# Order of the low-part splits of the transposed LN1 output on VectorE, and the waits of the first query-projection unit on TensorE

A Trainium2 kernel in raw Bass, reviewed for correctness before it was run.

## The reference

~~~python
import jax, jax.numpy as jnp
from jax import lax
import numpy as np
D_MODEL = 2048
BATCH = 1
SEQ = 256
DEPTH = 1
D_MIX = D_MODEL
D_CONF = D_MIX // 2
D_SC = D_MIX - D_CONF
CONF_KERNEL = 31
SC_KERNEL = 3
D_IN_PROJ = 2 * D_CONF + 3 * D_SC
PEER_HEADS = 8
N_KEYS = 128
N_EXPERTS = N_KEYS * N_KEYS
D_KEY = 256
D_HALF = D_KEY // 2
TOPK_HALF = 16
TOPK = 16
TOKEN_BLOCK = 128
LN_EPS = 1e-5
DEEPNORM_ALPHA = (2.0 * DEPTH) ** 0.25
DEEPNORM_BETA = (8.0 * DEPTH) ** -0.25
kernel_name = 'hybrid_conformer_shortconv_peer_layer'
def layer_norm(x, g, b):
    xf = x.astype(jnp.float32)
    mu = jnp.mean(xf, axis=-1, keepdims=True)
    var = jnp.mean(jnp.square(xf - mu), axis=-1, keepdims=True)
    y = (xf - mu) * lax.rsqrt(var + LN_EPS) * g.astype(jnp.float32) + b.astype(jnp.float32)
    return y.astype(x.dtype)
def causal_depthwise_conv(x, w, b):
    k, c = w.shape
    y = lax.conv_general_dilated(
        x, w[:, None, :].astype(x.dtype), window_strides=(1,), padding=[(k - 1, 0)],
        dimension_numbers=('NWC', 'WIO', 'NWC'), feature_group_count=c)
    return y + b
def peer_block(x_tok, w_q, sub_keys, peer_u, peer_v):
    t = x_tok.shape[0]
    q = (x_tok @ w_q).reshape(t, PEER_HEADS, 2, D_HALF)
    s = jnp.einsum('thpc,hpnc->thpn', q, sub_keys).astype(jnp.float32)
    s1, i1 = lax.top_k(s[:, :, 0], TOPK_HALF)
    s2, i2 = lax.top_k(s[:, :, 1], TOPK_HALF)
    cand = (s1[..., :, None] + s2[..., None, :]).reshape(t, PEER_HEADS, TOPK_HALF * TOPK_HALF)
    top_s, ci = lax.top_k(cand, TOPK)
    e1 = jnp.take_along_axis(i1, ci // TOPK_HALF, axis=-1)
    e2 = jnp.take_along_axis(i2, ci % TOPK_HALF, axis=-1)
    experts = e1 * N_KEYS + e2
    g = jax.nn.softmax(top_s, axis=-1)
    u_sel = peer_u[experts]
    act = jax.nn.gelu(jnp.einsum('td,thkd->thk', x_tok, u_sel), approximate=False)
    coef = act * g.astype(act.dtype)
    v_sel = peer_v[experts]
    return jnp.einsum('thk,thkd->td', coef, v_sel)
def setup_inputs(seed: int = 0) -> dict:
    key = jax.random.key(seed)
    ks = jax.random.split(key, 20)
    f32 = jnp.float32
    L = DEPTH
    def nrm(k, shape, scale):
        return jax.random.normal(k, shape, f32) * scale
    return {
        'x': jax.random.normal(ks[0], (BATCH, SEQ, D_MODEL), f32),
        'w_in': nrm(ks[1], (L, D_MODEL, D_IN_PROJ), D_MODEL ** -0.5),
        'b_in': nrm(ks[2], (L, D_IN_PROJ), 0.02),
        'conf_conv_w': nrm(ks[3], (L, CONF_KERNEL, D_CONF), CONF_KERNEL ** -0.5),
        'conf_conv_b': nrm(ks[4], (L, D_CONF), 0.02),
        'conf_ln_g': 1.0 + nrm(ks[5], (L, D_CONF), 0.02),
        'conf_ln_b': nrm(ks[6], (L, D_CONF), 0.02),
        'sc_conv_w': nrm(ks[7], (L, SC_KERNEL, D_SC), SC_KERNEL ** -0.5),
        'sc_conv_b': nrm(ks[8], (L, D_SC), 0.02),
        'w_out': nrm(ks[9], (L, D_MIX, D_MODEL), D_MIX ** -0.5 * DEEPNORM_BETA),
        'b_out': nrm(ks[10], (L, D_MODEL), 0.02),
        'ln1_g': 1.0 + nrm(ks[11], (L, D_MODEL), 0.02),
        'ln1_b': nrm(ks[12], (L, D_MODEL), 0.02),
        'w_q': nrm(ks[13], (L, D_MODEL, PEER_HEADS * D_KEY), D_MODEL ** -0.5),
        'sub_keys': nrm(ks[14], (L, PEER_HEADS, 2, N_KEYS, D_HALF), D_HALF ** -0.5),
        'peer_u': nrm(ks[15], (L, N_EXPERTS, D_MODEL), D_MODEL ** -0.5),
        'peer_v': nrm(ks[16], (L, N_EXPERTS, D_MODEL), DEEPNORM_BETA),
        'ln2_g': 1.0 + nrm(ks[17], (L, D_MODEL), 0.02),
        'ln2_b': nrm(ks[18], (L, D_MODEL), 0.02),
    }
def reference(x, w_in, b_in, conf_conv_w, conf_conv_b, conf_ln_g, conf_ln_b,
              sc_conv_w, sc_conv_b, w_out, b_out, ln1_g, ln1_b,
              w_q, sub_keys, peer_u, peer_v, ln2_g, ln2_b):
    splits = [D_CONF, 2 * D_CONF, 2 * D_CONF + D_SC, 2 * D_CONF + 2 * D_SC]
    for l in range(DEPTH):
        h = x @ w_in[l] + b_in[l]
        a_val, a_gate, sc_b, sc_c, sc_h = jnp.split(h, splits, axis=-1)
        a = a_val * jax.nn.sigmoid(a_gate)
        a = causal_depthwise_conv(a, conf_conv_w[l], conf_conv_b[l])
        a = jax.nn.silu(layer_norm(a, conf_ln_g[l], conf_ln_b[l]))
        s = sc_b * causal_depthwise_conv(sc_c * sc_h, sc_conv_w[l], sc_conv_b[l])
        y = jnp.concatenate([a, s], axis=-1) @ w_out[l] + b_out[l]
        x = layer_norm(DEEPNORM_ALPHA * x + y, ln1_g[l], ln1_b[l])
        x_blocks = x.reshape(-1, TOKEN_BLOCK, D_MODEL)
        wq_l, sk_l, u_l, v_l = w_q[l], sub_keys[l], peer_u[l], peer_v[l]
        f = lax.map(lambda xb: peer_block(xb, wq_l, sk_l, u_l, v_l), x_blocks)
        f = f.reshape(x.shape)
        x = layer_norm(DEEPNORM_ALPHA * x + f, ln2_g[l], ln2_b[l])
    return x
_drawn_inputs = setup_inputs
def setup_inputs(seed=0):
    import zlib
    import numpy as np
    out = dict(_drawn_inputs(seed))
    spreads = {}
    factors = {'conf_ln_g': 2.901, 'conf_ln_b': 3.508, 'sc_conv_b': 2.734, 'ln2_g': 2.826, 'ln2_b': 2.842}
    for name, (base, spread) in spreads.items():
        noise = np.random.default_rng([zlib.crc32(name.encode()), seed]).standard_normal(out[name].shape)
        drawn = base * np.exp(spread * noise) if base else spread * noise
        out[name] = __import__('jax').numpy.asarray(drawn.astype(out[name].dtype))
    for name, factor in factors.items():
        out[name] = (out[name] * factor).astype(out[name].dtype)
    return out
~~~

## The kernel before

This version passed the check below.

Parts that the change does not touch are left out, as marked.

~~~python
import concourse.bass as bass
from concourse import mybir
from contextlib import ExitStack
P = 128
T = 256
TB = T // P
D = 2048
KT = D // P
HALF = KT // 2
CONF_TILES = 8
SC_TILES = 8
TAPS = 31
SC_TAPS = 3
HEADS = 8
TOPK = 16
N_KEYS = 128
DCH = 512
NCH = D // DCH
GROUP = 4
GROUPS = N_KEYS // GROUP
BATCH = 8
INNER = 2
OUTER = BATCH // INNER
JOINED = 2
JCOLS = JOINED * DCH
NB = T // BATCH
PICKS = HEADS * TOPK
ROWS = 4
PICKS_IN = 8
PART_OF_TILE = 2
DUMP_ENDS = [16, 32, 48, 64, 80, 96, 112, 120, 124, 127, N_KEYS]
DUMPS = len(DUMP_ENDS)
PARTS = 2
LOWER = 2.0 ** 11
EXPONENT = 0x7F800000
FRACTION = 0x007FFFFF
ONE = 0x3F800000
ALPHA = 2.0 ** 0.25
EPS = 1e-5
RAW = 4
SPLIT = 4
LEAD = 3
HLEAD = LEAD + 1
U_CONF = 0
U_SC = U_CONF + 2 * 2 * CONF_TILES
U_OUT = U_SC + 3 * 2 * SC_TILES
U_Q = U_OUT + NCH * HALF
U_UP = U_Q + 2 * 2 * HEADS
U_DOWN = U_UP + 2 * N_KEYS
U_END = U_DOWN + 2 * NCH * GROUPS
EXP_AT = 5
SEL_AT = 14
U_ROUTED = U_UP + 36
GATE0 = 18
WIDE0 = GATE0
GATE_STEP = 3
COEF0_AT = 122
X1_BACK_AT, PIECE_STEP = 72, 16
DUMP_TILES = [115, 116, 117, 118, 119, 120, 121, 123, 126, 127]
LAST = 4
ORDER = [0, 2, 1, 3]
G_LAST = GROUPS - LAST
G_EARLY = 18
U_LAST = U_DOWN + 2 * NCH * G_LAST
def gate_tile(m):
    return GATE0 + GATE_STEP * m
def gated_tokens(c):
    return BATCH * len([m for m in range(NB) if gate_tile(m) <= c])
def coef_slot(g):
    return g % 2 if g <= G_LAST else 1 + g - G_LAST
def down_unit(g, j):
    if g < G_LAST:
        return U_DOWN + 2 * NCH * g + 2 * ORDER.index(j)
    return U_LAST + 2 * LAST * ORDER.index(j) + 2 * (g - G_LAST)
DOWN_ORDER = [(g, j, h) for g in range(G_LAST) for j in ORDER for h in range(2)] + \
    [(g, j, h) for j in ORDER for g in range(G_LAST, GROUPS) for h in range(2)]
def blocks_of(j):
    return [0] if j < JOINED else [0, 1]
X1_ORDER = [(0, 0), (0, 1), (0, 2), (1, 0), (1, 1), (0, 3), (1, 2), (1, 3)]
X1_HALF = 5
LN2_VECTOR = [(1, 0), (1, 1), (0, 0), (0, 1), (0, 2)]
LN2_POOL = [(1, 2), (1, 3), (0, 3)]
RAW_LATE = 3
RING = RAW + RAW_LATE
U_DEEP = U_DOWN + RAW
def raw_slot(u):
    return (u - U_DEEP) % RING if isinstance(u, int) and u >= U_DEEP else u % RAW
def raw_loads(u):
    before = U_DEEP // RAW if raw_slot(u) < RAW else 0
    return before + (u - U_DEEP) // RING + 1
def raw_before(u):
    if u < U_DEEP:
        return u - RAW
    if u - RING >= U_DEEP:
        return u - RING
    return u - RAW if raw_slot(u) < RAW else None
UNSPLIT = {U_DOWN + 2 * NCH * g + 5 for g in range(4, G_LAST, 2)}
V_UNITS = 2 * JOINED * GROUPS
PICK0 = 13
COPY0, COPY1 = 24, U_DOWN - 8
def unsplit(u):
    return isinstance(u, int) and u in UNSPLIT
def pick_unit(k):
    return U_DOWN + PICK0 + (U_LAST - U_DOWN + 16 - PICK0) * k // PICKS
def acts_issued(k):
    n = max(0, k - ROWS + 1)
    return min(PICKS, PICKS_IN + min(2 * n, n + PICKS_IN // 2))
PC_B = 0
PC_CW = PC_B + 2 * CONF_TILES + 3 * SC_TILES
PC_CB = PC_CW + CONF_TILES * TAPS
PC_LG = PC_CB + CONF_TILES
PC_LB = PC_LG + CONF_TILES
PC_SW = PC_LB + CONF_TILES
PC_SB = PC_SW + SC_TILES * SC_TAPS
PC_END = PC_SB + SC_TILES
def build(nc, x_t, x_nat, w_in, w_out, w_q, u_w, v_w, params, sub_keys, b_out, ln1_g, ln1_b, ln2_g, ln2_b, out):
    f32 = mybir.dt.float32
    f32r = mybir.dt.float32r
    bf16 = mybir.dt.bfloat16
    f16 = mybir.dt.float16
    u32 = mybir.dt.uint32
    ALU = mybir.AluOpType
    ACT = mybir.ActivationFunctionType
    AX = mybir.AxisListType
    ds = bass.ds
    ctx = ExitStack()
    with ctx:
        def sb(name, shape, dt, where=ctx):
            return where.enter_context(nc.sbuf_tensor(name, shape, dt))
        def sem(name):
            return ctx.enter_context(nc.semaphore(name))
# ... lines 132 to 228 left out
        x1_dram = nc.dram_tensor("x1_spill", [TB, P, D], f32, kind="Internal").ap()
        hid_dram = nc.dram_tensor("hid_spill", [P * N_KEYS * P, 1], f32, kind="Internal").ap()
        hid_tiles = hid_dram.rearrange("(p c t) o -> p c (t o)", c=N_KEYS, p=P, t=P)
        v_rows = nc.dram_tensor("v_rows", [N_KEYS * N_KEYS, JOINED * DCH], f32, kind="Internal").ap()
        v_rows_of = v_rows.rearrange("(p g e) (j c) -> p g e j c", p=P, e=2, c=DCH)
        psum = ctx.enter_context(nc.psum_tensor("psum", [P, 8, DCH], f32))
# ... lines 235 to 264 left out
        xhi_done = sem("xhi_done")
        xlo_done = sem("xlo_done")
        pool_done = sem("pool_done")
        iota_done = sem("iota_done")
# ... lines 269 to 294 left out
        x1_tr = sem("x1_tr")
        x1hi_done = sem("x1hi_done")
        x1lo_done = sem("x1lo_done")
        x1_out = sem("x1_out")
        res_in = sem("res_in")
# ... lines 300 to 349 left out
        PER_HEAD = 2 * 10 + 2 + 10
# ... lines 351 to 353 left out
        def vector_takes(u):
            return u < U_Q or u >= U_ROUTED
        @block.sync
        def _(sp):
# ... lines 358 to 396 left out
            stream(w_in, 0, 10 * RAW, U_OUT)
            stream(w_out, U_OUT, 0, U_Q - U_OUT)
            for dst, src in ((ln_g, ln1_g), (ln_b, ln1_b)):
                sp.dma_start(dst, src.to_broadcast([P, D])).then_inc(ln1_in, 16)
            for n, half_unit in enumerate((0, 2, 1, 3)):
                load(U_Q + n, w_q[half_unit])
                for m in range(copies_by(U_Q + n), copies_by(U_Q + n + 1)):
                    copy_unit(m)
            stream(w_q, U_Q, RAW, 2 * RAW)
            sp.wait_ge(x1_done, TB * NCH)
            sp.dma_start(x1_dram.rearrange("b p d -> p b d"), acc[:, :, :]).then_inc(x1_out, 16)
            stream(w_q, U_Q, 2 * RAW, U_UP - U_Q)
            stream(u_w, U_UP, 0, U_DOWN - U_UP)
            for n, (g, j, h) in enumerate(DOWN_ORDER):
# ... lines 411 to 430 left out
        def _(pool):
# ... lines 432 to 445 left out
            def stream_rest(first, end):
                assert first % RAW == 0 and end % RAW == 0
                with pool.Fori(first // RAW, end // RAW) as i:
                    for s in range(RAW):
                        if not vector_takes(end - RAW + s):
                            pool.wait_ge(hi_done, RAW * i + s + 1)
                            nc.gpsimd.tensor_tensor(w_lo[s][:, :], raw[:, s, :], w_hi[s][:, :].bitcast(f32),
                                                    ALU.subtract).then_inc(lo_done[s], SPLIT)
            stream_rest(U_Q, U_UP)
            stream_rest(U_UP, U_ROUTED)
            def gather_rows(k):
# ... lines 457 to 487 left out
        def _(act):
# ... lines 489 to 514 left out
            with act.Fori(0, CONF_TILES // 2) as i:
                for b in range(2):
                    u = U_CONF + 8 * i + 4 * b
                    t = 2 * i + b
                    for s in range(3):
                        hi(u + HLEAD + s, U_CONF + 4 * b + HLEAD + s)
                    act.wait_ge(used, USED0 + u + 4)
                    act.wait_ge(glu_done, GLU0 + t - 1)
                    nc.scalar.activation(sig[:, b, :], bank[2 + b][:, 0:T], ACT.Sigmoid,
                                         bias=prm[:, ds(PC_B + 2 * t + 1, 1)]).then_inc(sig_done, 1)
                    hi(u + HLEAD + 3, U_CONF + 4 * b + HLEAD + 3)
            for s in range(2):
                hi(U_SC + HLEAD + s, U_SC + HLEAD + s)
# ... lines 528 to 568 left out
            nc.scalar.activation(rstd[:, 1, :], mv[:, 1, 1:2], ACT.Sqrt).then_inc(ln_std, 1)
            for n, (b, d) in enumerate(X1_ORDER):
                act.wait_ge(x1_tr, n + 1)
                nc.scalar.activation(xt_hi[:, 4 * d:4 * d + 4, b * P:(b + 1) * P],
                                     x1_bank(b, d)[:, :].rearrange("p (k t) -> p k t", t=P), ACT.Copy)\
                    .then_inc(x1hi_done, 1)
            def scores_out(t):
                act.wait_ge(s_ready, t + 1)
                nc.scalar.activation(s_all[:, t, :], bank[6 + t % 2][:, 0:T], ACT.Copy).then_inc(s_copied, 1)
            for t in range(2 * HEADS):
                u = U_Q + 2 * t
                hi(u + HLEAD, u + HLEAD)
                if t:
# ... lines 582 to 636 left out
            for c in range(N_KEYS):
# ... lines 638 to 653 left out
                if c in DUMP_TILES:
                    dump(DUMP_TILES.index(c))
                if c == COEF0_AT:
                    coef_hi(0)
# ... lines 658 to 685 left out
        def _(dve):
# ... lines 687 to 703 left out
            def x_lo(c):
                dve.wait_ge(xhi_done, c + 1)
                tt(xt_lo[:, 4 * c:4 * c + 4, :], xt_raw[:, 4 * c:4 * c + 4, :],
                   xt_hi[:, 4 * c:4 * c + 4, :].bitcast(f32), ALU.subtract).then_inc(xlo_done, 1)
            lo(0, 0)
            x_lo(0)
            x_lo(1)
            lo(1, 1)
            x_lo(2)
            x_lo(3)
            lo(2, 2)
            dve.wait_ge(prm_in, 16)
            dve.wait_ge(pool_done, 5)
            def tap(t, k, first_wait):
                a = apad[:, ds(t, 1), k:k + T]
                w = prm[:, ds(PC_CW + TAPS * t + k, 1)]
                s = cacc[:, k % 2, ds(t, 1), :]
                dve.wait_ge(taps_done, TAPS0 + first_wait)
                if k == 0:
                    i = ts(s, a, w, prm[:, ds(PC_CB + t, 1)], ALU.mult, ALU.add)
                elif k == 1:
                    i = ts(s, a, w, None, ALU.mult)
                else:
                    i = stt(s, a, w, s, ALU.mult, ALU.add)
                i.then_inc(taps_done, 1)
            chain = [0]
            def link(ins):
                chain[0] += 1
                ins.then_inc(ln_chain, 1)
                return chain[0]
            def x1_in(b, d):
                return y_banks[d][b]
            def x2_in(b, d):
                return x2_place(b, d)
            def columns(x, b, d):
                return x[:, b, d * DCH:(d + 1) * DCH]
            def add_chunk(b, d):
                return link(tt(x1_in(b, d), x1_in(b, d), columns(acc, b, d), ALU.add))
            def chunk_stats(b, d, added, x_in):
                dve.wait_ge(ln_chain, added)
                return link(nc.vector.bn_stats(stats[:, b, d, :], x_in(b, d)))
            def moments(b):
                dve.wait_ge(ln_chain, chain[0])
                dve.wait_ge(ln_chain, link(nc.vector.bn_aggr(mv[:, b, :],
                                                             stats[:, b, :, :].rearrange("p c s -> p (c s)"))))
                nc.vector.tensor_scalar_add(mv[:, b, 1:2], mv[:, b, 1:2], EPS).then_inc(ln_var, 1)
            def inverse(b, count):
                dve.wait_ge(ln_std, count)
                return link(nc.vector.reciprocal(rstd[:, b, :], rstd[:, b, :]))
            def centre(b, d, g, x_in):
                return link(stt(x_in(b, d), x_in(b, d), mv[:, b, 0:1], g[:, d * DCH:(d + 1) * DCH],
                                ALU.subtract, ALU.mult))
            def scale(b, d, b_, needs, done, x_in, x_out):
                dve.wait_ge(ln_chain, needs)
                stt(columns(x_out, b, d), x_in(b, d), rstd[:, b, :], b_[:, d * DCH:(d + 1) * DCH],
                    ALU.mult, ALU.add).then_inc(done, 1)
            def x1_lo(n):
                b, d = X1_ORDER[n]
                dve.wait_ge(x1hi_done, n + 1)
                tt(xt_lo[:, 4 * d:4 * d + 4, b * P:(b + 1) * P], x1_bank(b, d)[:, :].rearrange("p (k t) -> p k t", t=P),
                   xt_hi[:, 4 * d:4 * d + 4, b * P:(b + 1) * P].bitcast(f32), ALU.subtract).then_inc(x1lo_done, 1)
            H1 = 14
            stream_lo(U_CONF + LEAD, 4)
            with dve.Fori(0, CONF_TILES // 2) as i:
                for b in range(2):
                    u = U_CONF + 8 * i + 4 * (b + 1) + LEAD
                    t = 2 * i + b
                    dve.wait_ge(sig_done, t + 1)
                    stt(apad[:, ds(t, 1), TAPS - 1:TAPS - 1 + T].rearrange("p a t -> p (a t)"), bank[b][:, 0:T],
                        prm[:, ds(PC_B + 2 * t, 1)], sig[:, b, :], ALU.add, ALU.mult).then_inc(glu_done, 1)
                    dve.wait_ge(glu_done, GLU0 + t + 1)
                    for s in range(4):
                        for k in range(H1 * s // 4, H1 * (s + 1) // 4):
                            tap(t, k, H1 * t + max(k - 1, 0))
                        lo(u + s, U_CONF + 4 * (b + 1) + LEAD + s)
            dve.wait_ge(xn_in, 16)
            dve.wait_ge(bo_in, 16)
            for b in range(TB):
                stt(acc[:, b, :], acc[:, b, :], ALPHA, bo[:, :], ALU.mult, ALU.add).then_inc(xres_done, 1)
                stream_lo(U_SC + LEAD + 4 + b, 1)
            T1 = H1 * CONF_TILES
            H2 = TAPS - H1
            LO_AT = (1, 4, 7, 10, 13, H2 - 1)
            MIX_AT = 9
            with dve.Fori(0, SC_TILES // 4) as i:
                for b in range(4):
                    u = U_SC + 24 * i + 6 * (b + 1) + LEAD
                    t = 4 * i + b
                    col = PC_B + 2 * CONF_TILES + 3 * t
                    def short_conv(step):
                        if step == 0:
                            return stt(scpad[:, 2:2 + T], bank[b % 2][:, 0:T], prm[:, ds(col, 1)], hval[:, b % 2, :],
                                       ALU.add, ALU.mult)
                        if step == 1:
                            return ts(sct[:, 0, :], scpad[:, 0:T], prm[:, ds(PC_SW + 3 * t, 1)],
                                      prm[:, ds(PC_SB + t, 1)], ALU.mult, ALU.add)
                        if step < 4:
                            tap_no = step - 1
                            return stt(sct[:, (step + 1) % 2, :], scpad[:, tap_no:tap_no + T],
                                       prm[:, ds(PC_SW + 3 * t + tap_no, 1)], sct[:, step % 2, :], ALU.mult, ALU.add)
                        return stt(smix[:, :], bank[4 + b % 2][:, 0:T], prm[:, ds(col + 2, 1)], sct[:, 0, :],
                                   ALU.add, ALU.mult)
                    dve.wait_ge(h_done, t + 1)
                    for k in range(H2):
                        if k < 5:
                            if k:
                                dve.wait_ge(sc_step, 5 * t + k)
                            short_conv(k).then_inc(sc_step, 1)
                        tap(t, H1 + k, T1 + H2 * t + max(k - 1, 0))
                        if k in LO_AT:
                            s = LO_AT.index(k)
                            lo(u + s, U_SC + 6 * (b + 1) + LEAD + s)
                        if k == MIX_AT:
# ... lines 817 to 835 left out
               ALU.subtract).then_inc(cen_done, 1)
            dve.wait_ge(sq_done, 1)
            sum_tiles(1, sqsum_done)
            stream_lo(o + 9, 3)
            dve.wait_ge(var_done, 1)
            nc.vector.tensor_scalar_add(lnt[:, 0, :], bank[2][:, 0:T], EPS).then_inc(veps_done, 1)
            stream_lo(o + 12, 1)
            dve.wait_ge(std_done, 1)
            nc.vector.reciprocal(lnt[:, 0, :], lnt[:, 1, :]).then_inc(veps_done, 1)
            dve.wait_ge(veps_done, 2)
            for h in range(2):
                sl = slice(4 * h, 4 * h + 4)
                tt(cacc[:, 0, sl, :], cacc[:, 0, sl, :], lnt[:, 0, :].unsqueeze(1).to_broadcast([P, 4, T]),
                   ALU.mult).then_inc(cnorm_done, 1)
            stream_lo(o + 13, 1)
            for h in range(2):
                dve.wait_ge(a_hi_done, h + 1)
                tt(mix_lo[:, 4 * h:4 * h + 4, :], cacc[:, 1, 4 * h:4 * h + 4, :],
                   mix_hi[:, 4 * h:4 * h + 4, :].bitcast(f32), ALU.subtract).then_inc(a_lo_done, 1)
                stream_lo(o + 14 + h, 1)
            lo_next = o + 16
            dve.wait_ge(xres_done, 2)
            for d in range(NCH - 1):
                stream_lo(lo_next, o + 21 + 4 * d - lo_next)
                lo_next = o + 21 + 4 * d
                dve.wait_ge(used, USED0 + U_OUT + 4 * (NCH + d + 1))
                added = [add_chunk(b, d) for b in range(TB)]
                for b in range(TB):
                    chunk_stats(b, d, added[b], x1_in)
            stream_lo(lo_next, U_Q + LEAD - lo_next)
            def centre1(b, d):
                return centre(b, d, ln_g, x1_in)
            def scale1(b, d, needs):
                scale(b, d, ln_b, needs, x1_done, x1_in, acc)
            d = NCH - 1
            dve.wait_ge(y0_done, 1)
            chunk_stats(0, d, add_chunk(0, d), x1_in)
            moments(0)
            dve.wait_ge(ln1_in, 32)
            c00 = centre1(0, 0)
            inverse(0, 1)
            c01 = centre1(0, 1)
            scale1(0, 0, c01 - 1)
            c02 = centre1(0, 2)
            scale1(0, 1, c01)
            scale1(0, 2, c02)
            dve.wait_ge(used, USED0 + U_Q)
            chunk_stats(1, d, add_chunk(1, d), x1_in)
            moments(1)
            c10 = centre1(1, 0)
            inverse(1, 2)
            c11 = centre1(1, 1)
            scale1(1, 0, c11 - 1)
            c03 = centre1(0, 3)
            scale1(1, 1, c11)
            for n in range(X1_HALF):
                x1_lo(n)
            c12 = centre1(1, 2)
            scale1(0, 3, c03)
            c13 = centre1(1, 3)
            scale1(1, 2, c12)
            scale1(1, 3, c13)
            for n in range(X1_HALF, TB * NCH):
                x1_lo(n)
            NEG = -3.0e38
            def top16(src, rest, v, idx, first):
                steps = [
                    lambda b: nc.vector.max(v(b, 0), src(b)),
                    lambda b: nc.vector.max_index(idx(b, 0), v(b, 0), src(b)),
                    lambda b: nc.vector.match_replace(rest(b), v(b, 0), src(b), NEG),
                    lambda b: nc.vector.max(v(b, 1), rest(b)),
                    lambda b: nc.vector.max_index(idx(b, 1), v(b, 1), rest(b)),
                ]
                needs = [None, 0, 0, 2, 3]
                for n, step in enumerate(steps):
                    for b in range(TB):
                        if needs[n] is not None:
                            dve.wait_ge(rt, first + 2 * needs[n] + b + 1)
                            dve.nop(nofuse=True)
                        step(b).then_inc(rt, 1)
            for t in range(2 * HEADS):
                h, two = t // 2, t % 2
                r0 = PER_HEAD * h + 10 * two
                dve.wait_ge(s_copied, t + 1)
                dve.nop(nofuse=True)
                top16(lambda b: s_all[:, t, b * P:(b + 1) * P],
                      lambda b: srest[:, b, :],
                      lambda b, e: hv[two][:, b, 8 * e:8 * e + 8],
                      lambda b, e: hidx[:, b, t, 8 * e:8 * e + 8], r0)
                if two:
                    r1 = PER_HEAD * h + 20
                    dve.wait_ge(rt, r1)
                    for b in range(TB):
                        tt(cand[:, b, :, :],
                           hv[0][:, b, :].unsqueeze(2).to_broadcast([P, TOPK, TOPK]),
                           hv[1][:, b, :].unsqueeze(1).to_broadcast([P, TOPK, TOPK]), ALU.add).then_inc(rt, 1)
                    dve.wait_ge(rt, r1 + 2)
                    dve.nop(nofuse=True)
                    top16(lambda b: cand[:, b, :, :].rearrange("p a k -> p (a k)"),
                          lambda b: crest[:, b, :],
                          lambda b, e: tv[:, b, h, 8 * e:8 * e + 8],
                          lambda b, e: tci[:, b, h, 8 * e:8 * e + 8], r1 + 2)
            R = [PER_HEAD * HEADS]
            def link_rt(ins):
                R[0] += 1
                ins.then_inc(rt, 1)
            dve.wait_ge(rt, R[0])
            tt(sel[:, 2], tv[:, :, :, :], tv[:, :, :, 0:1].to_broadcast([P, TB, HEADS, TOPK]),
               ALU.subtract).then_inc(rt_exp_in, 1)
            link_rt(nc.vector.tensor_single_scalar(tab_u[:, 0], tci[:, :, :, :], 4, ALU.logical_shift_right))
            link_rt(nc.vector.tensor_single_scalar(tab_u[:, 1], tci[:, :, :, :], 15, ALU.bitwise_and))
            dve.wait_ge(iota_done, 2)
# ... lines 948 to 1129 left out
                        pick(k)
                p, n = (u - U_LAST) // (2 * LAST), (u - U_LAST) % (2 * LAST)
                if u >= U_LAST and p and n in (2, 4):
                    j, b = ORDER[p - 1], n // 2 - 1
                    if b in blocks_of(j):
                        dve.wait_ge(used, USED0 + U_LAST + 2 * LAST * p)
                        dve.wait_ge(res_in, 16 * TB * NCH)
                        chunk_stats(b, j, add_down(b, j), x2_in)
                if u >= U_LAST and p == NCH - 1 and n in (5, 6):
                    dve.wait_ge(picked_done, PICKS)
                    chunk_stats(1, n - 5, add_down(1, n - 5), x2_in)
            def centre2(b, d):
                return centre(b, d, ln2g[:, :], x2_in)
            def scale2(b, d, needs):
                scale(b, d, ln2b[:, :], needs, fin, x2_in, res)
            def rstd_out():
                dve.wait_ge(ln_chain, chain[0])
                nc.vector.memset(stats[:, 1, 0, 0:1], 0.0).then_inc(ln2_rstd, 1)
            d = NCH - 1
            dve.wait_ge(v1_done, 1)
            chunk_stats(1, d, add_down(1, d), x2_in)
            moments(1)
            dve.wait_ge(ln2_in, 16 * 2 * NCH)
            c10 = centre2(1, 0)
            inverse(1, TB + 1)
            rstd_out()
            c11 = centre2(1, 1)
            scale2(1, 0, c10 + 1)
            scale2(1, 1, c11)
            dve.wait_ge(used, USED0 + U_END)
            chunk_stats(0, d, add_down(0, d), x2_in)
            moments(0)
            c00 = centre2(0, 0)
            inverse(0, TB + 2)
            rstd_out()
            c01 = centre2(0, 1)
            scale2(0, 0, c00 + 1)
            c02 = centre2(0, 2)
            scale2(0, 1, c01)
            scale2(0, 2, c02)
        @block.tensor
        def _(pe):
            mm = nc.tensor.matmul
            def stationary_unit(u, slot_u, half, dst, x_ready=None):
                wait_lo(pe, u, slot_u)
                hi_w, lo_w = w_hi[slot_u % SPLIT], w_lo[slot_u % SPLIT]
                for k in range(HALF):
                    kk = HALF * half + k
                    if x_ready and k % 4 == 0:
                        pe.wait_ge(x_ready, kk // 4 + 1)
                    sl = slice(k * P, (k + 1) * P)
                    st, en = half == 0 and k == 0, half == 1 and k == HALF - 1
                    mm(dst, hi_w[:, sl], xt_hi[:, kk, :], start=st, stop=False)
                    mm(dst, hi_w[:, sl], xt_lo[:, kk, :], start=False, stop=False)
                    i = mm(dst, lo_w[:, sl], xt_hi[:, kk, :], start=False, stop=en)
                i.then_inc(used, 1)
            def wide_unit(u, slot_u, half, both):
                wait_lo(pe, u, slot_u)
                hi_w, lo_w = w_hi[slot_u % SPLIT], w_lo[slot_u % SPLIT]
                for k in range(HALF):
                    kk = HALF * half + k
                    sl = slice(k * P, (k + 1) * P)
                    st, en = half == 0 and k == 0, half == 1 and k == HALF - 1
                    x_both = xt[:, kk, :, :].rearrange("p a t -> p (a t)")
                    if not en:
                        mm(both, hi_w[:, sl], x_both, start=st, stop=False)
                    i = mm(both[:, 0:T], lo_w[:, sl], xt_hi[:, kk, :], start=False, stop=False)
                    if en:
                        i = mm(both, hi_w[:, sl], x_both, start=False, stop=True)
                i.then_inc(used, 1)
            pe.wait_ge(pool_done, 5)
            for _ in range(28):
                nc.tensor.transpose(bank[7][:, 0:P], ident[:, :], ident[:, :])
            with pe.Fori(0, CONF_TILES // 2) as i:
                for b in range(2):
                    t = 2 * i + b
                    pe.wait_ge(glu_done, GLU0 + t - 1)
                    for w in range(2):
                        for h in range(2):
                            n = 4 * b + 2 * w + h
                            stationary_unit(U_CONF + 8 * i + n, U_CONF + n, h, bank[2 * w + b][:, 0:T], xlo_done)
            with pe.Fori(0, SC_TILES // 4) as i:
                for b in range(4):
                    t = 4 * i + b
                    if b < 2:
                        pe.wait_ge(glu_done, GLU0 + CONF_TILES - 1 + b)
                    pe.wait_ge(s_done, S0 + t - 1)
                    for w in range(3):
                        for h in range(2):
                            n = 6 * b + 2 * w + h
                            stationary_unit(U_SC + 24 * i + n, U_SC + n, h, bank[2 * w + b % 2][:, 0:T])
            def out_units(u0, k0, d, first, last):
                whole = not (last and d == NCH - 1)
                for n, blocks in [(n, [0, 1]) for n in range(4)] if whole else [(n, [b]) for b in (0, 1) for n in range(4)]:
                    wait_lo(pe, u0 + n, u0 + n)
                    hi_w, lo_w = w_hi[(u0 + n) % SPLIT], w_lo[(u0 + n) % SPLIT]
                    for k in range(2):
                        kk = k0 + 2 * n + k
                        if u0 < U_OUT + 4:
                            pe.wait_ge(s_done, S0 + kk - CONF_TILES + 1)
                        if u0 == U_OUT + 4 * NCH and k == 0:
                            pe.wait_ge(a_lo_done, n // 2 + 1)
                        st, en = first and n == 0 and k == 0, last and n == 3 and k == 1
                        w1, w2 = hi_w[:, k * DCH:(k + 1) * DCH], lo_w[:, k * DCH:(k + 1) * DCH]
                        for b in blocks:
                            a1, a2 = mix_hi[:, kk, b * P:(b + 1) * P], mix_lo[:, kk, b * P:(b + 1) * P]
                            dst = y_banks[d][b][:, :]
                            mm(dst, a1, w1, start=st, stop=False)
                            mm(dst, a1, w2, start=False, stop=False)
                            i = mm(dst, a2, w1, start=False, stop=en)
                    if 1 in blocks:
                        i.then_inc(used, 1)
                    elif n == 3:
                        i.then_inc(y0_done, 1)
            for d in range(2):
                out_units(U_OUT + 4 * d, CONF_TILES, d, True, False)
            pe.wait_ge(csum_done, 3)
            mm(bank[0][:, 0:T], ones[:, :], cacc[:, 1, 0, :], start=True, stop=True).then_inc(mean_done, 1)
            out_units(U_OUT + 8, CONF_TILES, 2, True, False)
            pe.wait_ge(sqsum_done, 3)
            mm(bank[2][:, 0:T], ones[:, :], cacc[:, 1, 0, :], start=True, stop=True).then_inc(var_done, 1)
            pe.wait_ge(veps_done, 1)
            out_units(U_OUT + 12, CONF_TILES, 3, True, False)
            for d in range(NCH):
                out_units(U_OUT + 16 + 4 * d, 0, d, False, True)
            pe.wait_ge(pool_done, 5)
            def transpose_x1(n):
                b, d = X1_ORDER[n]
                pe.wait_ge(x1_done, n + 1)
                for k in range(4):
                    i = nc.tensor.transpose(x1_bank(b, d)[:, k * P:(k + 1) * P],
                                            acc[:, b, d * DCH + k * P:d * DCH + (k + 1) * P], ident[:, :])
                i.then_inc(x1_tr, 1)
            for n in range(X1_HALF):
                transpose_x1(n)
            pe.wait_ge(keys_in, 16)
            def scores(t):
                pe.wait_ge(qt_done, t + 1)
                if t >= 2:
                    pe.wait_ge(s_copied, t - 1)
                for b in range(TB):
                    i = mm(bank[6 + t % 2][:, b * P:(b + 1) * P], q_t[t % 2][:, b * P:(b + 1) * P],
                           keys[:, N_KEYS * t:N_KEYS * (t + 1)], start=True, stop=True)
                i.then_inc(s_ready, 1)
            def up_half(c, h, c_ring, wide=False):
                u = U_UP + 2 * c + h
                if h == 0 and not (isinstance(c, int) and c < 2):
                    pe.wait_ge(gelu_done, PART_OF_TILE * (c - 1))
                if wide:
                    wide_unit(u, U_UP + 2 * c_ring + h, h, bank[c_ring % 2])
                else:
                    stationary_unit(u, U_UP + 2 * c_ring + h, h, bank[c_ring % 2][:, 0:T])
            pe.wait_ge(x1lo_done, X1_HALF)
            stationary_unit(U_Q, U_Q, 0, bank[4][:, 0:T])
            for n in range(X1_HALF, TB * NCH):
                transpose_x1(n)
            stationary_unit(U_Q + 1, U_Q + 1, 0, bank[5][:, 0:T])
            pe.wait_ge(x1lo_done, 8)
            for t in range(2):
                stationary_unit(U_Q + 2 + t, U_Q + 2 + t, 1, bank[4 + t][:, 0:T])
            scores(0)
            for t in range(2, 2 * HEADS):
                u = U_Q + 2 * t
                pe.wait_ge(qt_done, t - 1)
                stationary_unit(u, u, 0, bank[4 + t % 2][:, 0:T])
                scores(t - 1)
                stationary_unit(u + 1, u + 1, 1, bank[4 + t % 2][:, 0:T])
            pe.wait_ge(qt_done, 2 * HEADS - 1)
            up_half(0, 0, 0)
            scores(2 * HEADS - 1)
            up_half(0, 1, 0)
            pe.wait_ge(qt_done, 2 * HEADS)
            def up(c, c_ring, between=None, wide=False):
                up_half(c, 0, c_ring, wide)
                if between:
                    between()
                up_half(c, 1, c_ring, wide)
            def transpose_selections():
                pe.wait_ge(sel_done, 1)
                pe.wait_ge(once_done, 1)
                for w in range(3):
                    for b in range(TB):
                        i = nc.tensor.transpose(bank[4 + w][:, b * P:(b + 1) * P],
                                                sel[:, w, b].rearrange("p h k -> p (h k)"), ident[:, :])
                i.then_inc(sel_tr, 1)
            def gate_batch(m):
                pe.wait_ge(oh1_done, m + 1)
                pe.wait_ge(oh2_done, PARTS * m + PARTS)
                if not (isinstance(m, int) and m == 0):
                    pe.wait_ge(g_added, 2 * m)
                for t in range(BATCH):
                    i = mm(bank[2 + t // 2][:, (t % 2) * PARTS * N_KEYS:(t % 2 + 1) * PARTS * N_KEYS], oh1[:, t // INNER, :, t % INNER],
                           oh2g[:, t // INNER, :, :, t % INNER].rearrange("p w e -> p (w e)"), start=True, stop=True)
                i.then_inc(g_done, 1)
            up(1, 1)
            with pe.Fori(1, SEL_AT // 2) as i:
                for r in range(2):
                    up(2 * i + r, r)
            for c in range(SEL_AT // 2 * 2, GATE0):
                up(c, c, transpose_selections if c == SEL_AT else None)
            def gate_round(i, first):
                for r in range(2 * GATE_STEP):
                    m = 2 * i + r // GATE_STEP
                    up(GATE0 + 2 * GATE_STEP * i + r, r, (lambda: gate_batch(m)) if r % GATE_STEP == 0 else None, True)
            gate_round(0, True)
            with pe.Fori(1, NB // 2) as i:
# ... lines 1336 to 1394 left out
_OUT_SHAPE = (1, T, D)
def kernel(**inputs):
# ... lines 1397 to 1432 left out
    for name, value in laid.items():
        value = _np.ascontiguousarray(value)
        arrays[f"in_{name}_dram"] = value
        args.append(nc.dram_tensor(f"in_{name}_dram", value.shape, _mybir.dt.from_np(value.dtype),
                                   kind="ExternalInput").ap())
    args.append(nc.dram_tensor("out_dram", _OUT_SHAPE[1:], _mybir.dt.float32, kind="ExternalOutput").ap())
# ... lines 1439 to 1442 left out
~~~

## The change

The change lets the query projection start sooner after the first layer norm. VectorE finishes chunks (1,0) and (1,1), then splits the transposed chunks in a new `LO_ORDER`, so that both token blocks of column group 0 come first and those of group 1 next. TensorE no longer waits for five splits before unit `U_Q`. It waits for two splits before contraction tiles 0 to 3 and for four before tiles 4 to 7, through a `x_ready` argument that now returns a semaphore and a count.

~~~diff
--- before.py
+++ after.py
@@ -76,8 +76,9 @@
     [(g, j, h) for j in ORDER for g in range(G_LAST, GROUPS) for h in range(2)]
 def blocks_of(j):
     return [0] if j < JOINED else [0, 1]
 X1_ORDER = [(0, 0), (0, 1), (0, 2), (1, 0), (1, 1), (0, 3), (1, 2), (1, 3)]
+LO_ORDER = [(0, 0), (1, 0), (0, 1), (1, 1), (0, 2), (0, 3), (1, 2), (1, 3)]
 X1_HALF = 5
 LN2_VECTOR = [(1, 0), (1, 1), (0, 0), (0, 1), (0, 2)]
 LN2_POOL = [(1, 2), (1, 3), (0, 3)]
 RAW_LATE = 3
@@ -757,10 +758,10 @@
                 dve.wait_ge(ln_chain, needs)
                 stt(columns(x_out, b, d), x_in(b, d), rstd[:, b, :], b_[:, d * DCH:(d + 1) * DCH],
                     ALU.mult, ALU.add).then_inc(done, 1)
             def x1_lo(n):
-                b, d = X1_ORDER[n]
-                dve.wait_ge(x1hi_done, n + 1)
+                b, d = LO_ORDER[n]
+                dve.wait_ge(x1hi_done, X1_ORDER.index((b, d)) + 1)
                 tt(xt_lo[:, 4 * d:4 * d + 4, b * P:(b + 1) * P], x1_bank(b, d)[:, :].rearrange("p (k t) -> p k t", t=P),
                    xt_hi[:, 4 * d:4 * d + 4, b * P:(b + 1) * P].bitcast(f32), ALU.subtract).then_inc(x1lo_done, 1)
             H1 = 14
             stream_lo(U_CONF + LEAD, 4)
@@ -881,22 +882,21 @@
             scale1(0, 2, c02)
             dve.wait_ge(used, USED0 + U_Q)
             chunk_stats(1, d, add_chunk(1, d), x1_in)
             moments(1)
-            c10 = centre1(1, 0)
-            inverse(1, 2)
+            centre1(1, 0)
+            scale1(1, 0, inverse(1, 2))
             c11 = centre1(1, 1)
-            scale1(1, 0, c11 - 1)
+            scale1(1, 1, c11)
+            for n in range(X1_HALF - 1):
+                x1_lo(n)
             c03 = centre1(0, 3)
-            scale1(1, 1, c11)
-            for n in range(X1_HALF):
-                x1_lo(n)
             c12 = centre1(1, 2)
             scale1(0, 3, c03)
             c13 = centre1(1, 3)
             scale1(1, 2, c12)
             scale1(1, 3, c13)
-            for n in range(X1_HALF, TB * NCH):
+            for n in range(X1_HALF - 1, TB * NCH):
                 x1_lo(n)
             NEG = -3.0e38
             def top16(src, rest, v, idx, first):
                 steps = [
@@ -1175,9 +1175,9 @@
                 hi_w, lo_w = w_hi[slot_u % SPLIT], w_lo[slot_u % SPLIT]
                 for k in range(HALF):
                     kk = HALF * half + k
                     if x_ready and k % 4 == 0:
-                        pe.wait_ge(x_ready, kk // 4 + 1)
+                        pe.wait_ge(*x_ready(kk // 4))
                     sl = slice(k * P, (k + 1) * P)
                     st, en = half == 0 and k == 0, half == 1 and k == HALF - 1
                     mm(dst, hi_w[:, sl], xt_hi[:, kk, :], start=st, stop=False)
                     mm(dst, hi_w[:, sl], xt_lo[:, kk, :], start=False, stop=False)
@@ -1196,8 +1196,10 @@
                     i = mm(both[:, 0:T], lo_w[:, sl], xt_hi[:, kk, :], start=False, stop=False)
                     if en:
                         i = mm(both, hi_w[:, sl], x_both, start=False, stop=True)
                 i.then_inc(used, 1)
+            def x_split(c):
+                return xlo_done, c + 1
             pe.wait_ge(pool_done, 5)
             for _ in range(28):
                 nc.tensor.transpose(bank[7][:, 0:P], ident[:, :], ident[:, :])
             with pe.Fori(0, CONF_TILES // 2) as i:
@@ -1206,9 +1208,9 @@
                     pe.wait_ge(glu_done, GLU0 + t - 1)
                     for w in range(2):
                         for h in range(2):
                             n = 4 * b + 2 * w + h
-                            stationary_unit(U_CONF + 8 * i + n, U_CONF + n, h, bank[2 * w + b][:, 0:T], xlo_done)
+                            stationary_unit(U_CONF + 8 * i + n, U_CONF + n, h, bank[2 * w + b][:, 0:T], x_split)
             with pe.Fori(0, SC_TILES // 4) as i:
                 for b in range(4):
                     t = 4 * i + b
                     if b < 2:
@@ -1278,10 +1280,9 @@
                 if wide:
                     wide_unit(u, U_UP + 2 * c_ring + h, h, bank[c_ring % 2])
                 else:
                     stationary_unit(u, U_UP + 2 * c_ring + h, h, bank[c_ring % 2][:, 0:T])
-            pe.wait_ge(x1lo_done, X1_HALF)
-            stationary_unit(U_Q, U_Q, 0, bank[4][:, 0:T])
+            stationary_unit(U_Q, U_Q, 0, bank[4][:, 0:T], lambda d: (x1lo_done, 2 * d + 2))
             for n in range(X1_HALF, TB * NCH):
                 transpose_x1(n)
             stationary_unit(U_Q + 1, U_Q + 1, 0, bank[5][:, 0:T])
             pe.wait_ge(x1lo_done, 8)
~~~

## The check

The check is the build for the chip, then a run in the instruction-level simulator with its race detector on. The run must end, and the outputs must be finite and agree with the reference within bounds. The ways it can end:

A. it passes
B. a data race: two accesses to the same memory (SBUF, PSUM or DRAM) that nothing orders, a PSUM bank conflict among them
C. a semaphore race: a wait that different increments can meet, or an increment or clear that is not ordered with a wait and can change what the wait sees
D. deadlock or hang: instructions wait on each other for ever, whether the build finds the cycle, the simulator stops, or the run times out
E. NaN or inf turns up in an output or on the way
F. wrong values: finite, but they differ from the reference by more than the check allows
G. a read of memory that was never written or still holds another tile's data, or an access out of bounds
H. the build refuses the kernel: no space, an operand or instruction that the hardware rules do not allow, or a check of the builder such as low-precision accumulation
I. the chip stops the program with an error

## The review, before the run

**Data readiness for U_Q.** Half 0 reads `xt_hi` and `xt_lo` for kk 0..7, both blocks. The lambda gives `x1lo_done >= 2` at kk 0 and `>= 4` at kk 4. `LO_ORDER` starts (0,0),(1,0),(0,1),(1,1), so the operands are complete at each wait. Each `x1_lo` also waited for its high part. Safe.

**Old user of `x_ready`.** `x_split(c)` returns `xlo_done, c + 1`, the same count as before. Safe.

**VectorE chain.** `scale1(1, 0, inverse(1, 2))` waits for the reciprocal's own count, which equals the old `c11 - 1` and covers the centring before it. `scale1(1, 1, c11)` and the later scales wait for their own centring. The order of `x1_done` is still `X1_ORDER`. Safe.

**Deadlock.** The first four splits need `x1hi_done` up to 5. That needs five transposes and five scales, all issued earlier. Transposes 5..7 need `x1_done` 8, and VectorE reaches that count without needing them. `x1_lo(4)` needs high part 3; `x1_lo(5..7)` need 6..8. No cycle.

**PSUM, the doubtful place.** The old `pe.wait_ge(x1lo_done, X1_HALF)` did two jobs. It made the operands ready, and it proved that VectorE had finished reading the five transposed chunks out of PSUM before `stationary_unit(U_Q, U_Q, 0, bank[4][:, 0:T], ...)` overwrote bank 4. The new wait covers only (0,0) and (1,0) when the first `start=True` matmul is issued.

The definitions of `y_banks` and `x1_bank` are left out, so the owner of bank 4 must be inferred:

- Eight [128, 512] fp32 chunks fill all eight banks. `transpose_x1(n)` waits only for `x1_done >= n + 1`, so only banks of chunks already scaled are free. By induction the first five transposes go into their own y banks.
- The mean goes to bank 0 before the d=2 units, and the variance to bank 2 after them, while partial sums for d=0..2 are held. So d=3 owns banks 0 and 2.
- The d=0 output units start while short-conv tile 7 may be unread in banks 1, 3 and 5 (`bank[2 * w + b % 2]`). So d=0 lies within {4, 6, 7}. The pair 6 and 7, unused by the short conv, is the natural choice; having bank 4 there would lean on the position of `lo(U_OUT)` after `MIX_AT`.
- The old version passed, so bank 4 belongs to one of the first five chunks. With d=0 on 6 and 7, it holds (0,1), (1,1) or (0,2).

In each of those three cases the new code is unordered. After `x1_lo(1)` increments `x1lo_done` to 2, TensorE may write bank 4. VectorE goes straight on to `x1_lo(2)` for (0,1), then `x1_lo(3)` for (1,1); (0,2) comes only after the remaining scales. The likely layout, d=1 on banks 4 and 5, has `x1_lo(2)` reading bank 4 while the accumulation opens there. The wait at kk 4 is too late, because kk 0..3 have already written.

The Trainium skill's PSUM page says a TensorE write and a VectorE read in one bank and quadrant must be kept apart. Here no semaphore does so.

A second exposure is `stationary_unit(U_Q + 1, ..., bank[5])`. It is no longer ordered after `x1_lo` of (0,2), which matters if (0,2) sits in bank 5 or if a late transpose reuses its bank.

**Numerics.** Arithmetic is unchanged. Wrong values would only follow from the overwrite, and the race detector should report first.

The least trusted place is the `x1lo_done` count of 2 in front of the bank 4 write. It passes only if bank 4 belongs to column group 0.

Chances: A 0.22, B 0.69, C 0.02, D 0.02, E 0.01, F 0.02, G 0.01, H 0.01, I 0.00.

Forecast: B

## The result

The version failed with a data race.

~~~text
PsumBankConflict: PSUM bank conflict (core 0): PE WRITE(psum) and the earlier DVE READ(psum) both use PSUM bank 4, partitions 0-31, and nothing orders them: the earlier instruction is DVE instruction #475 and engine PE is only synchronized with DVE instructions through #474. Two engines may not access one 2048-byte PSUM bank within the same 32-partition quadrant at the same time, reads included and whether or not their bytes overlap (here partitions 0-127 on DVE and 0-127 on PE): the bank is one single-ported RAM per partition and the hardware does not arbitrate. On trn2 the NEFF runs to completion and NRT reports TRAINIUM_NC_ERROR_TYPE_PSUM_COLLISION (NRT_EXEC_COMPLETED_WITH_ERR, code 1004), a colliding read can return corrupted data and a colliding Activation or DVE write is mostly dropped; measured for every pairing of a PE write, an Activation read or write and a DVE read or write in one block, clean across quadrants and across banks. Order the two with a semaphore wait, or put them on different banks. (neuron-cc's scheduler fences such pairs, in a pass concourse does not run; Tile serializes the accesses to each PSUM bank.)
Prior Instruction I-7853 : DVE TensorTensor wait:S[x1hi_done]>=2 out=[dt.float32r@xt_set+2304:[[8192, 128], [512, 4], [1, 128]]] in=[dt.float32@psum_set+2048:[[4096, 128], [1, 512]], dt.float32@xt_set+2048:[[8192, 128], [512, 4], [1, 128]]] op=AluOpType.subtract  update:S[x1lo_done]++1
Current Instruction I-12601 :  PE Matmult wait:S[x1lo_done]>=2 out=[dt.float32@psum_set+2048:[[4096, 128], [1, 256]]] in=[dt.float32r@xt_set:[[8192, 128], [1, 256]], dt.float32r@w_hi0_set:[[1024, 128], [1, 128]]] start_tensor_calc=True stop_tensor_calc=False tile_size=(128, 128) tile_position=(0, 0) 
~~~

## The repair

A later version passed the same check. Against the failing version:

~~~diff
--- before.py
+++ after.py
@@ -71,19 +71,19 @@
 def down_unit(g, j):
     if g < G_LAST:
         return U_DOWN + 2 * NCH * g + 2 * ORDER.index(j)
     return U_LAST + 2 * LAST * ORDER.index(j) + 2 * (g - G_LAST)
 DOWN_ORDER = [(g, j, h) for g in range(G_LAST) for j in ORDER for h in range(2)] + \
     [(g, j, h) for j in ORDER for g in range(G_LAST, GROUPS) for h in range(2)]
 def blocks_of(j):
     return [0] if j < JOINED else [0, 1]
 X1_ORDER = [(0, 0), (0, 1), (0, 2), (1, 0), (1, 1), (0, 3), (1, 2), (1, 3)]
-LO_ORDER = [(0, 0), (1, 0), (0, 1), (1, 1), (0, 2), (0, 3), (1, 2), (1, 3)]
+LO_ORDER = [(0, 0), (0, 1), (1, 0), (1, 1), (0, 2), (0, 3), (1, 2), (1, 3)]
 X1_HALF = 5
 LN2_VECTOR = [(1, 0), (1, 1), (0, 0), (0, 1), (0, 2)]
 LN2_POOL = [(1, 2), (1, 3), (0, 3)]
 RAW_LATE = 3
 RING = RAW + RAW_LATE
 U_DEEP = U_DOWN + RAW
 def raw_slot(u):
     return (u - U_DEEP) % RING if isinstance(u, int) and u >= U_DEEP else u % RAW
 def raw_loads(u):
@@ -1275,19 +1275,19 @@
                 i.then_inc(s_ready, 1)
             def up_half(c, h, c_ring, wide=False):
                 u = U_UP + 2 * c + h
                 if h == 0 and not (isinstance(c, int) and c < 2):
                     pe.wait_ge(gelu_done, PART_OF_TILE * (c - 1))
                 if wide:
                     wide_unit(u, U_UP + 2 * c_ring + h, h, bank[c_ring % 2])
                 else:
                     stationary_unit(u, U_UP + 2 * c_ring + h, h, bank[c_ring % 2][:, 0:T])
-            stationary_unit(U_Q, U_Q, 0, bank[4][:, 0:T], lambda d: (x1lo_done, 2 * d + 2))
+            stationary_unit(U_Q, U_Q, 0, bank[4][:, 0:T], lambda d: (x1lo_done, d + 3))
             for n in range(X1_HALF, TB * NCH):
                 transpose_x1(n)
             stationary_unit(U_Q + 1, U_Q + 1, 0, bank[5][:, 0:T])
             pe.wait_ge(x1lo_done, 8)
             for t in range(2):
                 stationary_unit(U_Q + 2 + t, U_Q + 2 + t, 1, bank[4 + t][:, 0:T])
             scores(0)
             for t in range(2, 2 * HEADS):
                 u = U_Q + 2 * t
~~~

## Which parts matter

Each of these was run through the same check:

- only the part of the repair at lines 80 to 80 (from `LO_ORDER = [(0, 0), (1, 0), (0, 1), (1, 1), (0, 2), (0, 3), (1, 2), (1`) of the failing version: failed with a data race ("RaceCondition: Single-core race (core 0) / READ(xt) without proper synchronization with prior op WRITE(xt) which is Activation instruction #163, but this READ is only synchronized with Activation instructions through #161. / Prior Instruction I-3003 : ACT Activation wait:S[x1_tr]>=4 out=[dt.float32r@xt_set+128:[[8192, 128], [512, 4], [1, 128]]] in=[dt.float32@psum_set+3584:[[4096, 128], [1, 512]], 0, 1, 0] func=ActivationFunctionType.Copy  update:S[x1hi_done]++1")
- only the part of the repair at lines 1284 to 1284 (from `stationary_unit(U_Q, U_Q, 0, bank[4][:, 0:T], lambda d: (x1lo_done, 2 `) of the failing version: passed the check

## Why

**The fault.** The change replaces `pe.wait_ge(x1lo_done, X1_HALF)` with counts passed to the first query unit:

`stationary_unit(U_Q, U_Q, 0, bank[4][:, 0:T], lambda d: (x1lo_done, 2 * d + 2))`

The counts were chosen for the operands of the matmul. The old wait also freed its destination. Until their low-part splits have run, the transposed chunks still lie in PSUM, and VectorE reads them there through `x1_bank(b, d)`.

**The events.** `LO_ORDER` begins (0,0), (1,0), (0,1), (1,1).

1. `x1_lo(0)` and `x1_lo(1)` split (0,0) and (1,0), so `x1lo_done` reaches 2.
2. At kk 0 TensorE asks for `2 * 0 + 2` = 2 and goes on. Its operands, kk 0..3 of both blocks, are complete.
3. Its first matmul, with `start=True`, writes columns 0 to 255 of bank 4.
4. VectorE's next instruction, `x1_lo(2)`, may still be reading bank 4.

The message identifies that read. It waits for `x1hi_done` of 2, and index 1 of `X1_ORDER` is (0,1). Its PSUM input is `psum_set+2048`, which is 4 times 512, so bank 4. Its other input is at `xt_set+2048`, which is kk 4 at 512 elements per tile, block 0. The current instruction is a Matmult that waits for `x1lo_done` of 2, reads `xt_set` at kk 0 and writes `psum_set+2048`. TensorE is synchronized through DVE #474; the read is #475. That fits splits 2 and 3 in code order.

ScalarE's read of bank 4 is covered: `x1_lo(1)` waited for `x1hi_done` of 4, which follows the (0,1) activation. Only the VectorE read is loose. The wait for 4 at kk 4 is too late, since kk 0..3 have already written.

**The repair.** `lambda d: (x1lo_done, d + 3)` gives 3 at kk 0 and 4 at kk 4. In the failing version's own order, the first three splits are (0,0), (1,0), (0,1). At 3 the group 0 operands are ready and the bank 4 read is finished. At 4 the (1,1) part is ready too. This is a real order between the reader and the writer, so it cures the race. The run with that line alone passed, so it is sufficient.

**The `LO_ORDER` line.** The swap moves (0,1) before (1,0). The first three splits are the same set either way, so with `d + 3` it does nothing for correctness. Alone, it failed with a different race. A count of 2 then means (0,0) and (0,1), so the bank 4 read is ordered but the operands of (1,0) are not. The tool names the ACT write at `xt_set+128`, kk 0 block 1, whose wait `x1_tr` of 4 is index 3, (1,0). TensorE is synchronized only through ACT #161, two instructions before that write, #163.

The reordered scales, `x_split` and the `X1_HALF - 1` loops stand unchanged in passing runs and are not at fault.

**Not settled.** The definitions of `y_banks` and `x1_bank` are left out. The tool texts show (0,1) in bank 4 and (1,0) in bank 7; the other chunks' banks are not shown. Whether the `LO_ORDER` swap saves time is not shown either.

## On a chip

It could do harm, depending on timing: the Trainium skill's PSUM page reports that a TensorE write and a VectorE read in one bank and quadrant at once raise an error (status 1004), with the colliding read mostly returning wrong data. Even without a same-cycle collision, the code lets the `start=True` matmul overwrite columns of chunk (0,1) before its low part is taken, which would spoil `xt_lo`. No chip run of this kernel is shown.

## The review in hindsight

The review forecast B and named the cause. The step that decided it was noticing that the removed wait "did two jobs": it made the operands ready and proved that VectorE had finished reading PSUM before bank 4 was overwritten. It then inferred a layout with bank 4 in column group 1 and named `x1_lo(2)` on (0,1) as the likely reader. That is the instruction in the message.

The bank owner was an inference, because `y_banks` and `x1_bank` are left out, and the review said so.

One suspicion was not borne out. It warned that `stationary_unit(U_Q + 1, ..., bank[5])` is "no longer ordered after `x1_lo` of (0,2)". That line is untouched in the run of the wait change alone, which passed, so the lost order had no conflicting read behind it in this layout. The review had stated it conditionally.

## What to carry to other kernels

When a wait in front of a matmul is lowered or moved, list what the old count guaranteed for the destination bank as well as for the operands. A count that covers the inputs may still leave another engine reading the bank that the matmul is about to write. When a semaphore counts work done in a chosen order, the order and the count must be checked together: here swapping the order alone exchanged one race for another, while raising the count by one at the first wait was enough to pass the check.
